# A change to a kernel

A Trainium2 kernel in raw Bass. Each change is traced through the code before it is run; then its result is given, and at the end why.

## The inputs

From the reference program:

~~~python
D_MODEL = 1024
BATCH = 1
SEQ = 256
DEPTH = 2
CTX_LEN = 256
GRID_W = 64
MLA_H = 6
Q_RANK = 256
KV_RANK = 128
NOPE_D = 64
ROPE_D = 32
V_D = 64
QK_D = NOPE_D + ROPE_D
ROPE_BASE = 10000.0
ML_H = 4
ML_D = 96
ML_W = ML_H * ML_D
ML_CONV = 3
ML_CHUNK = 64
NA_H = 4
NA_D = 64
NA_W = NA_H * NA_D
WIN_R = 8
WIN_C = 16
MLA_W = MLA_H * V_D
D_MIX = MLA_W + ML_W + NA_W
SPLIT_SIZES = (Q_RANK, KV_RANK, ROPE_D, ML_W, ML_W, 4 * ML_H, NA_W, NA_W, NA_W)
N_IN = Q_RANK + KV_RANK + ROPE_D + 2 * ML_W + 4 * ML_H + 3 * NA_W
N_EXPERTS = 16
N_GROUPS = 4
EXPERTS_PER_GROUP = N_EXPERTS // N_GROUPS
TOP_K = 2
D_FF_EXPERT = 256
Q_BLOCK = 128
EPS = 1e-6
kernel_name = "hybrid_mla_mlstm_natten_moe_dit"
~~~

The reference program's inputs, by name, type and shape:

~~~text
x: float32 [1, 256, 1024]
c: float32 [1, 1024]
ctx: float32 [1, 256, 1024]
c_ctx: float32 [1024]
w_mod: float32 [2, 1024, 6144]
b_mod: float32 [2, 6144]
norm1_g: float32 [2, 1024]
norm2_g: float32 [2, 1024]
w_in: float32 [2, 1024, 1968]
w_out: float32 [2, 1024, 1024]
mla_qnorm_g: float32 [2, 256]
mla_w_uq: float32 [2, 256, 576]
mla_kvnorm_g: float32 [2, 128]
mla_w_ukv: float32 [2, 128, 768]
mla_q_g: float32 [2, 96]
mla_k_g: float32 [2, 96]
ml_conv_w: float32 [2, 3, 384]
ml_conv_b: float32 [2, 384]
ml_w_q: float32 [2, 4, 96, 96]
ml_w_k: float32 [2, 4, 96, 96]
ml_w_v: float32 [2, 4, 96, 96]
ml_gate_b: float32 [2, 16]
ml_norm_g: float32 [2, 384]
ml_skip: float32 [2, 384]
na_q_g: float32 [2, 64]
na_k_g: float32 [2, 64]
na_rpb: float32 [2, 4, 15, 31]
router_w: float32 [1024, 16]
router_b: float32 [16]
moe_w1: float32 [2, 16, 1024, 256]
moe_w3: float32 [2, 16, 1024, 256]
moe_w2: float32 [2, 16, 256, 1024]
~~~

## The kernel

This version passes the check below. Parts that the changes do not touch are left out, as marked.

~~~python
from contextlib import ExitStack
import numpy as np
import concourse.bass as bass
from concourse import mybir
F32 = mybir.dt.float32
U32 = mybir.dt.uint32
ALU = mybir.AluOpType
ACT = mybir.ActivationFunctionType
AX = mybir.AxisListType
P = 128
D = 1024
KD = D // P
DEPTH = 2
L = 256
T = 4
TOK = T * P
EPS = 1e-6
Q_RANK, KV_RANK, ROPE_D, NOPE_D, V_D = 256, 128, 32, 64, 64
QK_D = NOPE_D + ROPE_D
MLA_H = 6
ML_H, ML_D = 4, 96
ML_W = ML_H * ML_D
ML_C = ML_W // 128
BLOCKS = [(0, 0), (1, 0), (1, 1), (2, 1), (2, 2), (3, 2)]
def blocks_of(h):
    return [(i, c) for i, (hh, c) in enumerate(BLOCKS) if hh == h]
NA_H, NA_D = 4, 64
NA_W = NA_H * NA_D
GRID = 64
WIN_R, WIN_C = 8, 16
ROWS = L // GRID
N_E, N_G, FF = 16, 4, 256
OFF_Q = 0
OFF_U = Q_RANK + KV_RANK + ROPE_D
OFF_Z = OFF_U + ML_W
OFF_G = OFF_Z + ML_W
OFF_NQ = OFF_G + 4 * ML_H
OFF_NK = OFF_NQ + NA_W
N_IN = OFF_NK + 2 * NA_W
CAP = P
SEATS = (P, P // 2)
DIRECT = 2
NOWHERE = 65536.0
NEG = -1e30
BIG = 1e30
PA, PG, PNQ, PNK, PNV = 0, OFF_U, OFF_U + 16, OFF_U + 16 + NA_W, OFF_U + 16 + 2 * NA_W
PW = OFF_U + 16 + 3 * NA_W
CHUNK = {"A": (OFF_Q, OFF_U, PA), "B": (OFF_G, 16 + NA_W, PG), "C": (OFF_NK, 2 * NA_W, PNK)}
def tiles_q(l):
    return [0, 1, 2, 3] if l < DEPTH - 1 else [2, 3]
def allowed(d, t, j):
    if t // 2 != j // 2:
        return t >= 2
    return j <= t if d == 0 else j >= t
def runs(l, d, j, diagonal):
    ts = [t for t in tiles_q(l) if allowed(d, t, j) and (diagonal or t != j)]
    out = []
    for t in ts:
        if out and out[-1][1] == t:
            out[-1][1] = t + 1
        else:
            out.append([t, t + 1])
    return out
def rounds(l):
    if l < DEPTH - 1:
        return [(e,) for e in range(N_E)]
    return [(e, e + N_E // 2) for e in range(N_E // 2)]
def w2_after(l, e):
    if l < DEPTH - 1:
        return [e]
    half = N_E // 2
    if e == 0:
        return [0, half, 1, half + 1, 2, half + 2]
    return [e - half, e] if e >= half + 3 else []
def grid_block(l, d, j, t):
    at = [(jj, tt) for jj in range(T) for tt in tiles_q(l) if allowed(d, tt, jj)]
    return at.index((j, t))
def layer_of(s):
    return s[2] if s[0] in ("S", "ET", "RS", "PV", "OM") else s[1]
def p_cols(s):
    _, l, w, t = s
    c, n = CHUNK[w][2], CHUNK[w][1]
    if t not in tiles_q(l):
        if w == "A":
            return Q_RANK, n - Q_RANK
        if w == "B":
            return PG, 16
    return c, n
def keys_of(s):
    return TOK if s[3] >= 2 else L
def qkT_jobs(s):
    return [s + (w, i) for w in ("q", "k") if w == "k" or s[2] in tiles_q(s[1]) for i in (0, 1)]
PACK_DMAS = DEPTH * 9
PARAM_DMAS = DEPTH * 5 + 3
MODS = 12
MOD_FIRST = 4
MLN_MODS = (2, 2)
def weight_pieces():
    out = []
    out += [("modk", 0, i) for i in range(MOD_FIRST)]
    for l in range(DEPTH):
        out += [("w_u", l), ("w_B", l), ("w_A", l), ("w_C", l), ("w_z", l)]
        out += late_mods(l)
        out += [("wo_a", l), ("wo_b", l)]
        out += [("w13", l, e) for es in rounds(l) for e in es]
    return out
def late_mods(l):
    return [("mod", l, i) for i in range(MOD_FIRST, MODS)] + [("mod", l + 1, i) for i in range(MOD_FIRST)
                                                              if l < DEPTH - 1]
def raw_bank(l, j):
    if l < DEPTH - 1:
        return (j, 0) if j < 2 else (2, (j - 2) * L - L)
    return j // 2, (j % 2) * L - L
def raw_banks(l):
    return raw_bank(l, T - 1)[0] + 1
def spread(steps, fill):
    out, done = [], 0
    for i, st in enumerate(steps):
        out.append(st)
        while done < len(fill) and (done + 1) * len(steps) <= (i + 1) * (len(fill) + 1):
            out += fill[done]
            done += 1
    return out + [x for g in fill[done:] for x in g]
def unit_steps(l, b):
    units = [u for u in UNITS if u[0] == b and u[1] == l]
    pairs = [units[i:i + 2] for i in range(0, len(units), 2)]
    s = []
    for i in range(len(pairs) + 2):
        if i < len(pairs):
            s += [("S",) + u for u in pairs[i]]
        if 0 <= i - 1 < len(pairs):
            s += [("ET",) + u for u in pairs[i - 1]] + [("RS",) + pairs[i - 1][1]]
        if 0 <= i - 2:
            s += [("PV",) + pairs[i - 2][1], ("OM",) + pairs[i - 2][1]]
    return s
def merge(x, y):
    n, out, j = len(x), [], 0
    for i, st in enumerate(x):
        out.append(st)
        while j < len(y) and j * n < (i + 1) * len(y):
            out.append(y[j])
            j += 1
    return out + y[j:]
def make_schedule():
    s = []
    for l in range(DEPTH):
        tq = tiles_q(l)
        sq = sorted({t // 2 for t in tq})
# ... lines 149 to 197 left out
        for t in tq:
# ... lines 199 to 204 left out
            if t == 2 and 0 in sq:
                s += [("router", l, 0), ("rT", l, 0)]
            if t == 3 and 0 in sq:
                s += [("oh", l, 0)]
        s += [("h2T", l, t, n) for t in tq if t < 2 for n in (0, 1)]
        s += [("hT", l, 2, 1, kp) for kp in range(4)] + [("router", l, 1), ("rT", l, 1)]
        s += [("h2T", l, t, n) for t in (2, 3) for n in (0, 1)]
        s += [("pfx", l, 1), ("oh", l, 1)]
        s += [("xT", l, 0), ("ab", l, 0), ("xT", l, 1), ("slots", l), ("xg", l, 2)]
        nr = len(rounds(l))
        for e in range(nr):
            s += [("ab", l, e + 1)] if e + 1 < nr else []
            s += [("gbc2", l)] if e == 0 else []
            s += [("yT", l, e)]
            s += [("xT", l, e + 2)] if e + 2 < nr else []
            s += [("y", l, e)]
# ... lines 221 to 230 left out
UNITS = [(b, l, t, h, h == nh - 1) for l in range(DEPTH) for b, nh in ((1, NA_H), (0, MLA_H))
         for t in tiles_q(l) for h in range(nh)]
UNIT_AT = {u: i for i, u in enumerate(UNITS)}
def build(nc, a):
    pieces = weight_pieces()
    piece_at = {p: i for i, p in enumerate(pieces)}
    SLOTS = 3
    schedule = make_schedule()
    home, before, last_in = [], [], {}
# ... lines 240 to 249 left out
    RING = 6
    jobs = []
    last_job_of_piece = {}
    def add(key, piece=None):
        jobs.append(key)
        if piece is not None:
            last_job_of_piece[piece] = key
    for st in schedule:
# ... lines 258 to 276 left out
        elif k in ("gT", "cols", "iota"):
# ... lines 278 to 306 left out
        elif k in ("S", "ET"):
# ... lines 308 to 316 left out
                last_job_of_piece[(p, l)] = st
        elif k in ("router", "rT", "h2T", "pfx"):
            add(st)
        elif k == "xT":
            add(st + (0,))
            add(st + (1,))
        elif k == "gbc2":
# ... lines 324 to 337 left out
    job_at = {k: i for i, k in enumerate(jobs)}
# ... lines 339 to 344 left out
    with ctx:
        def sb(name, cols, parts=P):
            return ctx.enter_context(nc.sbuf_tensor(name, [parts, cols], F32))
        def sem(name):
            return ctx.enter_context(nc.semaphore(name))
        bank = [ctx.enter_context(nc.psum_tensor(f"bank{i}", [P, 512], F32)) for i in range(8)]
        def view(reg, off, *shape, parts=P):
            n = int(np.prod(shape))
            ap = reg[0:parts, off:off + n]
            if len(shape) == 2:
                return ap.rearrange("p (a b) -> p a b", a=shape[0])
            if len(shape) == 3:
                return ap.rearrange("p (a b c) -> p a b c", a=shape[0], b=shape[1])
            return ap
        X = sb("X", T * D)
        Xv = view(X, 0, T, D)
        WORK = sb("WORK", 4096)
        XS = view(WORK, 0, T, D)
        H = sb("H", 4608)
        HT = view(H, 0, KD, TOK)
        MLAT = view(H, 0, 3, TOK)
        HS = view(H, 0, T, ML_W)
        MLT = view(H, 1536, ML_C, TOK)
        NAT = view(H, 3584, 2, TOK)
        NAT_ = view(H, 3584, 2 * TOK)
        PR = sb("PROJ", T * PW)
        PRv = view(PR, 0, T, PW)
        M = sb("BRANCH", 9984)
        UT = view(M, 0, ML_C, TOK)
        MQ = view(M, 0, ML_H, TOK, parts=ML_D)
        ZS = view(M, 2048, ML_C, TOK)
        UC = view(M, 4096, ML_C, TOK)
        MK = view(M, 6144, ML_H, TOK, parts=ML_D)
        MV = view(M, 8192, T, ML_H, 97)
        CT = view(M, 0, 3, TOK)
        QTM = [view(M, 1536 + 576 * i, MLA_H, QK_D) for i in (0, 1)]
        KTM = [view(M, 2688 + 576 * i, MLA_H, QK_D) for i in (0, 1)]
        QT = view(M, 3840, MLA_H, TOK, parts=QK_D)
        KT = view(M, 6912, MLA_H, TOK, parts=QK_D)
        VV = PRv[:, :, 0:MLA_H * V_D].rearrange("p t (h e) -> p t h e", h=MLA_H)
        XG = [view(M, 1024 * i, D) for i in (0, 1, 2)]
        OH = [view(M, 3072 + 64 * k, T * N_E) for k in (0, 1)]
        PICK = view(M, 3328, T * N_E)
        PROD = view(M, 3392, T * N_E)
        ASSIGN = view(M, 3456, T * N_E)
        TABS = view(M, 3520, N_E, 4)
        SLOTF = view(M, 3584, 2 * T)
        ACC = view(M, 0, T, D)
        GB = view(M, 4096, 2, D)
        HID = [view(M, 6144 + 256 * i, FF) for i in (0, 1)]
        RROW = view(M, 6144, TOK, parts=N_E)
        HIDT = [view(M, 6656 + 256 * i, 2, P) for i in (0, 1)]
        TH = [view(M, 7168 + 256 * i, FF) for i in (0, 1)]
        YT = view(M, 7680, 512)
        YO = [view(M, 7680 + 1024 * i, D) for i in (0, 1)]
        SEND = [[view(M, 8704 + P * (T * r + t), P) for t in range(T)] for r in range(DIRECT)]
        N_R = sb("NA", 4096)
        XGT = [view(N_R, 1024 * i, KD, P) for i in (0, 1)]
        NQT = view(N_R, 0, 2, TOK)
        NKT = view(N_R, 1024, 2, TOK)
        BIAS = view(N_R, 2048, 2, NA_H, L)
        RINGW = sb("RINGW", SLOTS * 4096)
        W2R = sb("W2R", 2 * 2048)
        MROW = [W2R[:, 3072 + 512 * i:3584 + 512 * i] for i in (0, 1)]
        NEGMU = sb("NEGMU", 2 * TOK, ML_H)
        NEGMUv = view(NEGMU, 0, 2, TOK, parts=ML_H)
        ROW = view(WORK, 0, 4, TOK, parts=ML_H)
        GEM = view(WORK, 2048, 4, TOK, parts=ML_H)
        GRIDB = [view(WORK, 1280 * i, 1280) for i in range(3)]
        E_ = [[view(WORK, 512 * i, TOK) for i in (0, 1)] + [view(r, 512 * i, TOK) for i in (0, 1)] for r in (N_R, H)]
        PT = [[view(WORK, 1024 + 512 * i, 4, P) for i in (0, 1)] + x for x in (
            [view(N_R, 1024 + 512 * i, 4, P) for i in (0, 1)], [view(H, 1024, 4, P), view(W2R, 0, 4, P)])]
        SQN = view(M, 6144, 512)
        SQC = view(M, 6656, 384)
        SQU = [view(WORK, 2432 + 576 * i, MLA_H, QK_D) for i in (0, 1)]
        SWAP = [view(WORK, 3584 + 192 * i, MLA_H, ROPE_D) for i in (0, 1)]
        IDENT = sb("IDENT", P)
        PACK = M[:, 9984 - 3 * P:9984]
        COLS = sb("COLS", 3 * P)
        MODC = sb("MODC", DEPTH * 96)
        MODv = [view(MODC, 96 * l, 48, 2) for l in range(DEPTH)]
        AMOD = sb("AMOD", DEPTH * 32)
        AMv = [view(AMOD, 32 * l, 2, KD, 2) for l in range(DEPTH)]
        CS = sb("CS", 16)
        CSZ = sb("CSZ", KD * 32)
        CSZv = view(CSZ, 0, KD, 32)
        INCL = sb("INCL", P)[:, :]
        IOTA = sb("IOTA", P)
        SEAT = sb("SEAT", DIRECT * 2 * T)
        ROPE = sb("ROPE", 2 * 2 * ROPE_D + 16 + 8 * T)
        RANK = ROPE[:, 2 * 2 * ROPE_D:2 * 2 * ROPE_D + 16]
        ENT = view(ROPE, 2 * 2 * ROPE_D + 16, T, 2, 4)
        ROv = view(ROPE, 0, 2, 2, ROPE_D)
        BC = sb("BC", 2 * 352 + 16)
        GEMC = sb("GEMC", 4 * T * ML_H)
        GC = view(GEMC, 0, 4, T, ML_H)
        ST = sb("ST", 256)
        PAD = sb("PAD", 128, 56)
        RWT = sb("RWT", KD * N_E)
        RW = view(RWT, 0, KD, N_E)
        WVT = sb("WVT", 6 * ML_D)
        GATE = sb("GATE", T * N_E)
        GATEv = view(GATE, 0, T, N_E)
        RT = sb("RT", 448)
        LASTC = sb("LASTC", 16)
        IDX = ctx.enter_context(nc.sbuf_tensor("IDX", [P, 2 * T + 2 * N_E + 1], U32))
        SLOTU = IDX[:, 0:2 * T]
        TOKU = IDX[:, 2 * T:2 * T + N_E]
        PAIRU = IDX[:, 2 * T + N_E:2 * T + 2 * N_E]
        OVER = IDX[:, 2 * T + 2 * N_E:2 * T + 2 * N_E + 1]
# ... lines 455 to 463 left out
        SHIFT = 2 * GRID + 1
        BROW = GRID * SHIFT
        scratch = nc.dram_tensor("bias_rows", [2 * NA_H * 7, BROW], F32, kind="Internal").ap()
        h2_rows = nc.dram_tensor("h2_rows", [TOK, D], F32, kind="Internal").ap()
        slots = [nc.dram_tensor(f"slots_{l}", [CAP * N_E, 4], F32, kind="Internal").ap() for l in range(DEPTH)]
        pairs = nc.dram_tensor("pairs", [2 * TOK, D], F32, kind="Internal").ap()
# ... lines 470 to 530 left out
        route_ready = sem("route_ready")
        slots_stored = sem("slots_stored")
        slots_loaded = sem("slots_loaded")
        index_ready = sem("index_ready")
        iota_ready = sem("iota_ready")
        send_ready = sem("send_ready")
        xg_loaded = [sem(f"xg_loaded_{i}") for i in range(3)]
        ys_stored = [sem(f"ys_stored_{i}") for i in range(2)]
        pair_loaded = [sem(f"pair_loaded_{i}") for i in range(T)]
        dn = [{w: sem(f"dense_{w}_{l}") for w in ("loaded", "ab", "tanh", "half", "hid", "T", "ht", "y", "acc",
                                                 "zero", "gate", "stored")} for l in range(DEPTH)]
        dve_step = sem("dve_step")
        act_step = sem("act_step")
        pool_step = sem("pool_step")
        block = ctx.enter_context(nc.Block())
        def bank_of(key):
            return bank[job_at[key] % RING]
        def full_of(key):
            n = job_at[key]
            return full[n % RING], n // RING + 1
        def free_of(key):
            n = job_at[key]
            return free[n % RING], n // RING + 1
        def slot(p):
            h = home[piece_at[p]]
            return WORK[:, :] if h == SLOTS else M[:, 0:4096] if h > SLOTS else RINGW[:, 4096 * h:4096 * (h + 1)]
        def loaded(p):
            i = piece_at[p]
            return slot_loaded[home[i]], 16 * loads_upto[i]
# ... lines 560 to 562 left out
        for i, p in enumerate(pieces):
            seen[home[i]] += parts_of.get(p[0], 1)
            loads_upto.append(seen[home[i]])
        def tick(eng, s):
            eng.sem_inc(s, 1)
        rstd_keys = []
# ... lines 569 to 576 left out
        def order(kind):
            return {s: i + 1 for i, s in enumerate(x for x in schedule if x[0] == kind)}
# ... lines 579 to 581 left out
        OM_n, pfx_n = order("OM"), order("pfx")
# ... lines 583 to 585 left out
        send_n = lambda l, st, r: sum(len(tiles_q(m)) // 2 for m in range(l)) * DIRECT + (
            len(tiles_q(l)) // 2 - 2 + st) * DIRECT + r + 1
        xg_home, xg_used = {}, [0] * 3
        for m in range(DEPTH):
            for r in range(DIRECT, len(rounds(m))):
                xg_used[r % 3] += 1
                xg_home[(m, r)] = (r % 3, xg_used[r % 3])
        expert_n = lambda l, e: l * N_E + e
        expert_key = lambda n: (n // N_E, n % N_E)
        resid_at, c = {}, 0
# ... lines 596 to 599 left out
        def resid_for(s):
            return resid_at[("wo", s[1], s[3])] if s[2] == 2 else resid_at[("moe_out", s[1] - 1, s[3])]
        def mpv_before(s):
            g = grid_key[grid_n[s] - 3]
            return pv_at[("mpv",) + g[1:]]
        def grid(l, h, d, j, t0, t1):
            o = P * grid_block(l, d, j, t0)
            return GRIDB[grid_n[("mgrid", l, h, d)] % 3][:, o:o + (t1 - t0) * P]
        def two_diagonals(l, h, d, t):
            a_, b_ = grid(l, h, d, t, t, t + 1), grid(l, h, d, t + 1, t + 1, t + 2)
            return bass.AP(tensor=a_.tensor, offset=a_.offset,
                           ap=[list(a_.ap[0]), [b_.offset - a_.offset, 2], [1, P]])
        def pairs_upto(s, i):
            per = [len(tiles_q(m)) // 2 for m in range(DEPTH)]
            before = sum(per[k[1]] for k in grid_key.values() if grid_n[k] < grid_n[s])
            return before + i + 1
        def less_mean(h):
            return ST[:, 232 + 4 * (h % 2):236 + 4 * (h % 2)]
        def spread_sum(h):
            return ST[:, 240 + 4 * (h % 2):244 + 4 * (h % 2)]
        def h2_row(l, t):
            return XS[:, t, :] if l < DEPTH - 1 else XG[t - 2]
        def conv_tmp(s):
            return WORK[:, 512 * (s[2] % 2):512 * (s[2] % 2) + TOK]
        def ssq_cols(s):
            o = 176 + 2 * (ssq_at[s] % 4)
            return ST[:, o:o + 2]
        def exps(u):
            return E_[UNITS[u][0]][u % 4]
        def turned(u):
            return PT[UNITS[u][0]][u % 4]
        def pair_at(u):
            return pv_at[("PV",) + UNITS[u | 1]]
        def sums_turned(key):
            o = 160 + 2 * (OM_n[("OM",) + key[1:]] % 4)
            return ST[:, o:o + 2]
        def neg_max(u):
            return ST[:, 192 + u % 4:193 + u % 4]
        def exp_sums(u, n):
            o = 200 + 2 * (u // 2 % 8) + u % 2
            return ST[:, o:o + n]
        def stat(n, w=16):
            return ST[:, 16 * (n % 4):16 * (n % 4) + w], ST[:, 64 + 16 * (n % 4):64 + 16 * (n % 4) + w]
        POOL_HALF = RT[:, 432:448]
        CIN = RT[0:16, 0:P]
        def rstd_width(s):
            if s[0] == "norm":
                return 1
            if s[0] == "mln2":
                return len(tiles_q(s[1]))
            if s[0] == "cnorm":
                return 2
            return 12 if s[0] == "uqk" else 8
        SMALL_PARTS = 3 * len(BLOCKS) + 2
        def small_views(l):
            s = W2R
            wq = s[:, 0:576].rearrange("p (b e) -> p b e", b=6)
            wk = s[:, 576:1152].rearrange("p (b e) -> p b e", b=6)
            wv = WVT[:, :].rearrange("p (b e) -> p b e", b=6)
            uq = s[:, 1152:2304].rearrange("p (k n) -> p k n", k=2)
            ukv = s[:, 2304:3072]
            return wq, wk, wv, uq, ukv
# ... lines 662 to 671 left out
        def _(sp):
            def load_mod(p, done):
                c = 512 * p[2]
                sp.dma_start(slot(p).rearrange("p (k n) -> p k n", k=KD),
                             a["w_mod"][p[1]].rearrange("(k p) n -> p k n", p=P)[:, :, c:c + 512]).then_inc(done, 16)
            def load_w2(l, e):
                b, _ = w2_home[(l, e)]
                sp.dma_start(W2B[b].rearrange("p (k n) -> p k n", k=2),
                             a["moe_w2"][l, e].rearrange("(k p) n -> p k n", p=P)).then_inc(w2_loaded[b], 16)
            def dense_weights(l):
                nt = len(tiles_q(l))
                sp.wait_ge(route_ready, pfx_n[("pfx", l, 1)])
                over = sp.value_load(OVER[0:1, :])
                with sp.If(over > 0):
                    sp.wait_ge(*full_of(("y", l, len(rounds(l)) - 1, 1)))
                    with sp.Fori(0, N_E) as e:
                        sp.wait_ge(dn[l]["acc"], e * nt + 1)
                        w13 = RINGW[:, 0:4096].rearrange("p (k n) -> p k n", k=KD)
                        w2 = RINGW[:, 4096:6144].rearrange("p (k n) -> p k n", k=2)
                        sp.dma_start(w13[:, :, 0:FF], a["moe_w1"][l][e].rearrange("(k p) f -> p k f", p=P)).then_inc(
                            dn[l]["loaded"], 16)
                        sp.dma_start(w13[:, :, FF:2 * FF],
                                     a["moe_w3"][l][e].rearrange("(k p) f -> p k f", p=P)).then_inc(
                            dn[l]["loaded"], 16)
                        sp.dma_start(w2, a["moe_w2"][l][e].rearrange("(k p) n -> p k n", p=P)).then_inc(
                            dn[l]["loaded"], 16)
                    sp.wait_ge(dn[l]["acc"], N_E * nt + 1)
                    n = expert_n(l, len(rounds(l)))
                    sp.wait_ge(ys_stored[0], 16 * ((n + 1) // 2))
                    sp.wait_ge(ys_stored[1], 16 * (n // 2))
                    for t in tiles_q(l):
                        sp.dma_start(pairs[t * P:(t + 1) * P, :], ACC[:, t, :]).then_inc(dn[l]["stored"], 16)
                        sp.dma_start(pairs[TOK + t * P:TOK + (t + 1) * P, :], XS[:, t, :]).then_inc(
                            dn[l]["stored"], 16)
                    sp.wait_ge(dn[l]["stored"], 32 * nt)
# ... lines 707 to 778 left out
        def w2_of(l, e):
            b, n = w2_home[(l, e)]
            return W2B[b].rearrange("p (k n) -> p k n", k=2), w2_loaded[b], 16 * n
        @block.gpsimd
        def _(pool):
            step = [0]
            def link(ins):
                step[0] += 1
                ins.then_inc(pool_step, 1)
                pool.wait_ge(pool_step, step[0])
# ... lines 789 to 841 left out
            for s in schedule:
# ... lines 843 to 848 left out
                if k == "gates":
                    if l == 0:
                        link(pool.memset(WVT[:, :], 0.0))
                    else:
                        pool.wait_ge(*full_of(("y", l - 1, len(rounds(l - 1)) - 1, 1)))
                    pool.memset(W2R[:, 0:1152], 0.0).then_inc(small_zero, 1)
                    if l == 0:
                        prepare_dram()
                    if l:
                        pool.wait_ge(nmax_ready, max(UNIT_AT[u] for u in UNITS if u[1] == l - 1) + 1)
                    load_bias(l)
                elif k == "mgrid":
# ... lines 861 to 867 left out
                elif k == "pfx":
                    pool.wait_ge(route_ready, pfx_n[s])
                    for t in (2 * s[2], 2 * s[2] + 1):
                        for c in (0, 1):
                            pool.indirect_dma_start(
                                slots[l], bass.IndirectOffsetOnAxis(ap=SLOTU[:, 2 * t + c:2 * t + c + 1], axis=0),
                                ENT[:, t, c, :], None, bounds_check=CAP * N_E - 1, oob_is_err=False).then_inc(
                                slots_stored, 16)
                elif k == "slots":
                    pool.wait_ge(slots_stored, 32 * sum(len(tiles_q(m)) for m in range(l + 1)))
                    nr = len(rounds(l))
                    pool.dma_start(TABS[:, 0:nr, :], slots[l][0:P * nr, :].rearrange("(p e) c -> p e c", e=nr)).then_inc(
                        slots_loaded, 16)
                elif k == "xg":
# ... lines 882 to 884 left out
                    if e == DIRECT:
                        pool.wait_ge(index_ready, l + 1)
                        pool.wait_ge(h2_stored, 16 * sum(len(tiles_q(m)) for m in range(l + 1)))
                    if e >= 3:
                        pool.wait_ge(*full_of(("xT", l, max(e - 3, DIRECT - 1), 1)))
                    pool.indirect_dma_start(XG[b], None, h2_rows,
                                            bass.IndirectOffsetOnAxis(ap=TOKU[:, e:e + 1], axis=0),
                                            bounds_check=TOK - 1, oob_is_err=False).then_inc(xg_loaded[b], 16)
                elif k == "ys":
                    e = s[2]
# ... lines 895 to 897 left out
                    pool.indirect_dma_start(pairs, bass.IndirectOffsetOnAxis(ap=PAIRU[:, e:e + 1], axis=0),
                                            YO[n % 2], None, bounds_check=2 * TOK - 1, oob_is_err=False).then_inc(
                        ys_stored[n % 2], 16)
        @block.scalar
        def _(act):
            step = [0]
            def link(ins):
                step[0] += 1
                ins.then_inc(act_step, 1)
                act.wait_ge(act_step, step[0])
# ... lines 908 to 911 left out
            def pack(r0, r1, c, n, src):
                act.dma_start(PACK[r0:r1, c:c + n], src).then_inc(pack_loaded, 16)
# ... lines 914 to 924 left out
            act.wait_ge(cond_full, 1)
            act.activation(RT[:, 128:144], bank[7][:, 0:16], ACT.Tanh, scale=0.5).then_inc(csilu_ready, 1)
            for s in schedule:
                k, l = s[0], layer_of(s)
# ... lines 929 to 1176 left out
        def _(pe):
            def open_bank(key):
                n = job_at[key]
                if n >= RING:
                    pe.wait_ge(free[n % RING], n // RING)
            def flip(out, in_):
                k = in_.shape[0]
                return pe.transpose(out, in_, IDENT[0:k, 0:k])
            def open_acc(key):
                n = acc_at[key]
                if n >= 2:
                    pe.wait_ge(acc_free, n - 1)
                return bank[6 + n % 2]
# ... lines 1190 to 1193 left out
            for s in schedule:
# ... lines 1195 to 1474 left out
                elif k == "router":
                    st = s[2]
                    open_bank(s)
                    for kp in range(4):
                        pe.wait_ge(*free_of(("hT", l, 2, st, kp)))
                    for kk in range(KD):
                        ins = pe.matmul(bank_of(s)[0:N_E, 0:L], RW[:, kk, :], HT[:, kk, st * L:(st + 1) * L],
                                        start=kk == 0, stop=kk == KD - 1)
                    ins.then_inc(full_of(s)[0], 1)
                elif k == "rT":
                    open_bank(s)
                    pe.wait_ge(*free_of(("router",) + s[1:]))
                    for i in (0, 1):
                        ins = flip(bank_of(s)[:, 16 * i:16 * i + 16], RROW[:, i * P:(i + 1) * P])
# ... lines 1489 to 1493 left out
                        ins = flip(bank_of(s)[:, c * P:(c + 1) * P], HT[:, 4 * n + c, t * P:(t + 1) * P])
                    ins.then_inc(full_of(s)[0], 1)
                elif k == "pfx":
                    open_bank(s)
                    pe.wait_ge(assign_ready, pfx_n[s])
                    ones = RANK[:, 15:16].broadcast_to([P, P])
                    tiles = [t for t in tq if t < 2 * s[2] + 2]
                    for i in (0, 1):
                        out = bank_of(s)[:, 16 * i:16 * i + 16]
                        before = [t for t in tiles if t < 2 * s[2] + i]
                        for t in before:
                            pe.matmul(out, ones, ASSIGN[:, 16 * t:16 * t + 16], start=t == before[0], stop=False)
                        t = 2 * s[2] + i
                        pe.matmul(out, INCL, ASSIGN[:, 16 * t:16 * t + 16], start=not before, stop=True)
                    for t in tiles:
                        ins = pe.matmul(bank_of(s)[:, 64:80], ones, ASSIGN[:, 16 * t:16 * t + 16],
                                        start=t == tiles[0], stop=t == tiles[-1])
                    ins.then_inc(full_of(s)[0], 1)
                elif k == "iota":
                    open_bank(s)
                    pe.wait_ge(params_loaded, 16 * PARAM_DMAS)
                    pe.matmul(bank_of(s)[:, 0:P], ENT[:, 0, 0, 0:1].broadcast_to([P, P]), IDENT[:, :], start=True,
                              stop=True, is_transpose=True).then_inc(full_of(s)[0], 1)
                elif k == "xT" and s[2] < DIRECT:
                    r = s[2]
                    for t in tq:
                        for n in (0, 1):
                            pe.wait_ge(*free_of(("h2T", l, t, n)))
                    pe.wait_ge(send_ready, send_n(l, 1, r))
                    for i in (0, 1):
                        open_bank(s + (i,))
                        for c in range(4):
                            o = (4 * i + c) * P
                            for t in tq:
                                ins = pe.matmul(bank_of(s + (i,))[:, c * P:(c + 1) * P], h2_row(l, t)[:, o:o + P], SEND[r][t],
                                                start=t == tq[0], stop=t == tq[-1])
                        ins.then_inc(full_of(s + (i,))[0], 1)
                elif k == "xT":
                    b, n = xg_home[(l, s[2])]
                    pe.wait_ge(xg_loaded[b], 16 * n)
# ... lines 1534 to 1539 left out
                elif k == "ab":
# ... lines 1541 to 1543 left out
                    for x in rounds(l)[e]:
                        pe.wait_ge(*loaded(("w13", l, x)))
                    pe.wait_ge(*free_of(("xT", l, e, 0)))
                    pe.wait_ge(*free_of(("xT", l, e, 1)))
                    for kk in range(KD):
                        for i, x in enumerate(rounds(l)[e]):
# ... lines 1550 to 1609 left out
        def _(dve):
            step = [0]
            def link(ins):
                step[0] += 1
                ins.then_inc(dve_step, 1)
                dve.wait_ge(dve_step, step[0])
# ... lines 1616 to 1627 left out
            def rstd(s, n):
                w = rstd_width(s)
                m, r = stat(rstd_at[s])
                return m[:, 0:w], r[:, 0:w]
            def of_tiles(ap, t):
                return ap[:, 16 * t:16 * t + 32].rearrange("p (t e) -> p t e", e=16)
            def bcast(ap, n):
                return ap.unsqueeze(2).broadcast_to([ap.shape[0], ap.shape[1], n])
            for s in schedule:
# ... lines 1637 to 1722 left out
                    def nat(ap, d):
                        return ap if d == 0 else ap.rearrange("p (s t) -> p s t", s=2)[:, :, ::-1]
                    def plain(ap, d):
                        return ap if d == 0 else ap.rearrange("p (s t) -> p s t", s=2)
# ... lines 1727 to 1906 left out
                    def each(op):
                        for x in both[:-1]:
                            op(*x)
                        link(op(*both[-1]))
# ... lines 1911 to 1920 left out
                        def swapped(x_, rr, g_, sw):
                            x4 = x_[:, :, NOPE_D:].rearrange("p h (a b c) -> p h a b c", a=2, b=2)
                            s5 = sw.rearrange("p h (a b c) -> p h a b c", a=2, b=2)
                            for b_ in (0, 1):
                                sb_ = sin[:, :, b_, :].unsqueeze(1).broadcast_to([P, MLA_H, 2, 8])
                                o = dve.tensor_tensor(s5[:, :, :, b_, :], x4[:, :, :, 1 - b_, :], sb_, ALU.mult)
                            return o
# ... lines 1928 to 2015 left out
                elif k == "rT":
# ... lines 2017 to 2033 left out
                    link(dve.tensor_reduce(gs, pr, AX.X, ALU.max))
                    g3 = gs.rearrange("p (t g) -> p t g", g=4)
                    mx = RT[:, 240:240 + nt]
                    def first_max(v3, m_, out3, wts, width):
                        link(dve.tensor_reduce(m_, v3, AX.X, ALU.max))
                        link(dve.tensor_tensor(out3, v3, bcast(m_, width), ALU.is_equal))
                        link(dve.tensor_tensor(out3, out3, wts, ALU.mult))
                        link(dve.tensor_reduce(m_, out3, AX.X, ALU.max))
                        link(dve.tensor_tensor(out3, out3, bcast(m_, width), ALU.is_equal))
                    wt16 = RANK.unsqueeze(1).broadcast_to([P, nt, 16])
                    wt4 = RANK[:, 12:16].unsqueeze(1).broadcast_to([P, nt, 4])
                    ing = RT[:, 244:244 + ng].rearrange("p (t g) -> p t g", g=4)
                    first_max(g3, mx, ing, wt4, 4)
                    off = RT[:, 260:260 + ng]
                    link(dve.tensor_scalar(off, RT[:, 244:244 + ng], -1.0, BIG, ALU.add, ALU.mult))
                    link(dve.tensor_tensor(s4, s4, bcast(off, 4), ALU.add))
                    oh0, oh1, gt, prod = of_tiles(OH[0], t0), of_tiles(OH[1], t0), of_tiles(RT[:, 280:], 0), of_tiles(
                        PROD, 0)
                    first_max(s3, mx, oh0, wt16, 16)
                    link(dve.scalar_tensor_tensor(s3, oh0, -4.0 * BIG, s3, ALU.mult, ALU.add))
                    first_max(s3, mx, oh1, wt16, 16)
                    dve.tensor_tensor(of_tiles(ASSIGN, t0), oh0, oh1, ALU.add).then_inc(assign_ready, 1)
                    dve.wait_ge(assign_ready, pfx_n[("pfx",) + s[1:]])
                    link(dve.tensor_tensor(gt, of_tiles(ASSIGN, t0), a3, ALU.mult))
                    link(dve.tensor_reduce(mx, gt, AX.X, ALU.add))
# ... lines 2059 to 2065 left out
                elif k == "pfx":
                    t0 = 2 * s[2]
                    dve.wait_ge(*full_of(s))
                    bk = bank_of(s)
                    prod, pick, most = of_tiles(PROD, 0), of_tiles(PICK, 0), RT[:, 240:241]
                    less = RANK if l < DEPTH - 1 else LASTC[:, :]
                    link(dve.scalar_tensor_tensor(pick, of_tiles(bk, 0), float(len(rounds(l))),
                                                  less.unsqueeze(1).broadcast_to([P, 2, 16]), ALU.mult, ALU.subtract))
                    link(dve.tensor_reduce(most, bk[:, 64:80], AX.X, ALU.max))
                    tick(dve, free_of(s)[0])
                    for c in (0, 1):
                        link(dve.tensor_tensor(prod, of_tiles(OH[c], t0), pick, ALU.mult))
                        link(dve.tensor_reduce(SLOTF.rearrange("p (t c) -> p t c", c=2)[:, t0:t0 + 2, c], prod, AX.X,
                                               ALU.add))
                    if s[2]:
                        link(dve.tensor_scalar(OVER, most, float(SEATS[l]), None, ALU.is_gt))
                    dve.tensor_copy(SLOTU[:, 2 * t0:2 * t0 + 4], SLOTF[:, 2 * t0:2 * t0 + 4]).then_inc(route_ready, 1)
                elif k == "iota":
                    dve.wait_ge(*full_of(s))
                    dve.tensor_copy(IOTA[:, :], bank_of(s)[:, 0:P]).then_inc(iota_ready, 1)
                    dve.wait_ge(iota_ready, 1)
                    tick(dve, free_of(s)[0])
                elif k == "oh":
                    t0, nr = 2 * s[2], len(rounds(l))
                    seat = lambda r, t, c: SEAT[:, 2 * T * r + 2 * t + c:2 * T * r + 2 * t + c + 1]
                    dve.wait_ge(route_ready, pfx_n[("pfx",) + s[1:]])
                    for r in range(DIRECT):
                        link(dve.tensor_scalar(SEAT[:, 2 * T * r + 2 * t0:2 * T * r + 2 * t0 + 4],
                                               SLOTF[:, 2 * t0:2 * t0 + 4], -float(r), 1.0 / nr, ALU.add, ALU.mult))
                    for r in range(DIRECT):
# ... lines 2096 to 2098 left out
                        for t in (t0, t0 + 1):
                            ins = dve.scalar_tensor_tensor(SEND[r][t], IOTA[:, :], seat(r, t, 1), SEND[r][t],
                                                           ALU.is_equal, ALU.add)
                        ins.then_inc(send_ready, 1)
                elif k == "slots":
                    dve.wait_ge(slots_loaded, 16 * (l + 1))
                    dve.tensor_copy(TOKU, TABS[:, :, 0])
                    dve.tensor_copy(PAIRU, TABS[:, :, 2]).then_inc(index_ready, 1)
                elif k == "xT":
                    n = expert_n(l, s[2])
                    dve.wait_ge(*full_of(s + (0,)))
                    if n >= 2:
                        dve.wait_ge(*full_of(("ab",) + expert_key(n - 2)))
                    dve.tensor_copy(XGT[n % 2][:, 0:4, :].rearrange("p k t -> p (k t)"),
                                    bank_of(s + (0,))[:, :]).then_inc(free_of(s + (0,))[0], 1)
                elif k == "ab":
# ... lines 2115 to 2121 left out
                    if e < DIRECT:
                        dve.tensor_tensor(HID[n % 2], HID[n % 2], bk[:, FF:2 * FF], ALU.mult).then_inc(hid_ready, 1)
                    else:
                        dve.scalar_tensor_tensor(HID[n % 2], HID[n % 2], TABS[:, e, 1:2], bk[:, FF:2 * FF],
# ... lines 2126 to 2188 left out
INPUTS = ["x", "c", "ctx", "c_ctx", "w_mod", "b_mod", "norm1_g", "norm2_g", "w_in", "w_out", "mla_qnorm_g",
# ... lines 2190 to 2192 left out
def shape_constants():
# ... lines 2194 to 2202 left out
    rank = np.tile(np.arange(16, 0, -1, dtype=np.float32), (P, 1))
# ... lines 2204 to 2210 left out
def kernel(**inputs):
# ... lines 2212 to 2219 left out
    for name, v in data.items():
        arrays[f"in_{name}"] = v
        aps[name] = nc.dram_tensor(f"in_{name}", v.shape, _mybir.dt.from_np(v.dtype), kind="ExternalInput").ap()
    aps["out"] = nc.dram_tensor("out_x", (1, L, D), F32, kind="ExternalOutput").ap()
# ... lines 2224 to 2227 left out
~~~

## The check

Each version is built for the chip and then run in the instruction-level simulator with its race detector on. The run must end, and the outputs must be finite and agree with the reference within bounds. A version can fail by a data race, a semaphore race, a deadlock, NaN or inf, wrong values, a read of memory that it has not written, or a refusal by the build. The simulator fills memory that was never written with NaN and refuses most reads of bytes that still belong to an earlier tile. The race detector takes semaphore waits and drains, with what follows from them, as order. Queue order serves between TensorE's matmuls and transposes, except in the row-tile case below; on another engine it does not order a compute instruction's write after an earlier compute instruction's read, whatever the distance. It also counts as data races, when nothing orders them, two engines on one PSUM bank and 32-partition quadrant, reads included; two matmuls from different row tiles of one tiling mode into one bank and quadrant; and two Pool instructions in which different Q7 cores both read or both write the same 16 partitions, the cores being counted from each operand's start partition. A wait on an engine's compute instruction covers its earlier compute instructions. Most reads of SBUF or PSUM bytes last written under another tensor's name are refused, padding included.

## Change 1, to the kernel above

~~~diff
--- before.py
+++ after.py
@@ -39,7 +39,7 @@
 N_IN = OFF_NK + 2 * NA_W
 CAP = P
 SEATS = (P, P // 2)
-DIRECT = 2
+DIRECT = 1
 NOWHERE = 65536.0
 NEG = -1e30
 BIG = 1e30
@@ -207,14 +207,17 @@
             if t == 3 and 0 in sq:
                 s += [("oh", l, 0)]
         s += [("h2T", l, t, n) for t in tq if t < 2 for n in (0, 1)]
-        s += [("hT", l, 2, 1, kp) for kp in range(4)] + [("router", l, 1), ("rT", l, 1)]
-        s += [("h2T", l, t, n) for t in (2, 3) for n in (0, 1)]
-        s += [("pfx", l, 1), ("oh", l, 1)]
-        s += [("xT", l, 0), ("ab", l, 0), ("xT", l, 1), ("slots", l), ("xg", l, 2)]
+        early = 0 in sq
+        s += [("hT", l, 2, 1, kp) for kp in range(4)] + ([("xTe", l, 0)] if early else [])
+        s += [("router", l, 1), ("rT", l, 1)]
+        s += [("h2T", l, t, n) for t in (2, 3) for n in (0, 1)] + ([("xTe", l, 1)] if early else [])
+        s += [("pfx", l, 1), ("oh", l, 1), ("tot", l)]
+        s += [("xT", l, 0), ("slots", l), ("xg", l, 1), ("xg", l, 2), ("ab", l, 0)]
+        s += [("yT", l, 0), ("xT", l, 1), ("y", l, 0), ("xg", l, 3), ("ys", l, 0)]
+        s += [("ab", l, 1), ("gbc2", l), ("xT", l, 2)]
         nr = len(rounds(l))
-        for e in range(nr):
+        for e in range(1, nr):
             s += [("ab", l, e + 1)] if e + 1 < nr else []
-            s += [("gbc2", l)] if e == 0 else []
             s += [("yT", l, e)]
             s += [("xT", l, e + 2)] if e + 2 < nr else []
             s += [("y", l, e)]
@@ -317,7 +320,9 @@
                 last_job_of_piece[(p, l)] = st
         elif k in ("router", "rT", "h2T", "pfx"):
             add(st)
-        elif k == "xT":
+            if k == "pfx" and st[2]:
+                add(("tot", l))
+        elif k == "xT" and st[2] >= DIRECT:
             add(st + (0,))
             add(st + (1,))
         elif k == "gbc2":
@@ -534,6 +539,9 @@
         index_ready = sem("index_ready")
         iota_ready = sem("iota_ready")
         send_ready = sem("send_ready")
+        over_ready = sem("over_ready")
+        sent_full = [sem(f"sent_full_{i}") for i in range(2)]
+        sent_free = [sem(f"sent_free_{i}") for i in range(2)]
         xg_loaded = [sem(f"xg_loaded_{i}") for i in range(3)]
         ys_stored = [sem(f"ys_stored_{i}") for i in range(2)]
         pair_loaded = [sem(f"pair_loaded_{i}") for i in range(T)]
@@ -543,12 +551,18 @@
         act_step = sem("act_step")
         pool_step = sem("pool_step")
         block = ctx.enter_context(nc.Block())
+        def sent(key):
+            return key[0] == "xT" and key[2] < DIRECT
         def bank_of(key):
-            return bank[job_at[key] % RING]
+            return bank[RING + key[3]] if sent(key) else bank[job_at[key] % RING]
         def full_of(key):
+            if sent(key):
+                return sent_full[key[3]], key[1] + 1
             n = job_at[key]
             return full[n % RING], n // RING + 1
         def free_of(key):
+            if sent(key):
+                return sent_free[key[3]], key[1] + 1
             n = job_at[key]
             return free[n % RING], n // RING + 1
         def slot(p):
@@ -588,8 +602,8 @@
         xg_home, xg_used = {}, [0] * 3
         for m in range(DEPTH):
             for r in range(DIRECT, len(rounds(m))):
-                xg_used[r % 3] += 1
-                xg_home[(m, r)] = (r % 3, xg_used[r % 3])
+                xg_used[(r + 1) % 3] += 1
+                xg_home[(m, r)] = ((r + 1) % 3, xg_used[(r + 1) % 3])
         expert_n = lambda l, e: l * N_E + e
         expert_key = lambda n: (n // N_E, n % N_E)
         resid_at, c = {}, 0
@@ -680,7 +694,7 @@
                              a["moe_w2"][l, e].rearrange("(k p) n -> p k n", p=P)).then_inc(w2_loaded[b], 16)
             def dense_weights(l):
                 nt = len(tiles_q(l))
-                sp.wait_ge(route_ready, pfx_n[("pfx", l, 1)])
+                sp.wait_ge(over_ready, l + 1)
                 over = sp.value_load(OVER[0:1, :])
                 with sp.If(over > 0):
                     sp.wait_ge(*full_of(("y", l, len(rounds(l)) - 1, 1)))
@@ -885,8 +899,8 @@
                     if e == DIRECT:
                         pool.wait_ge(index_ready, l + 1)
                         pool.wait_ge(h2_stored, 16 * sum(len(tiles_q(m)) for m in range(l + 1)))
-                    if e >= 3:
-                        pool.wait_ge(*full_of(("xT", l, max(e - 3, DIRECT - 1), 1)))
+                    if e >= 2:
+                        pool.wait_ge(*full_of(("xT", l, max(e - 3, 0), 1)))
                     pool.indirect_dma_start(XG[b], None, h2_rows,
                                             bass.IndirectOffsetOnAxis(ap=TOKU[:, e:e + 1], axis=0),
                                             bounds_check=TOK - 1, oob_is_err=False).then_inc(xg_loaded[b], 16)
@@ -1494,40 +1508,45 @@
                         ins = flip(bank_of(s)[:, c * P:(c + 1) * P], HT[:, 4 * n + c, t * P:(t + 1) * P])
                     ins.then_inc(full_of(s)[0], 1)
                 elif k == "pfx":
+                    ones = RANK[:, 15:16].broadcast_to([P, P])
+                    early, t = [x for x in tq if x < 2 * s[2]], 2 * s[2]
+                    of = lambda x, n=1: ASSIGN[:, 16 * x:16 * x + 16 * n]
                     open_bank(s)
+                    for x in early:
+                        pe.matmul(bank_of(s)[:, 0:32].rearrange("p (i e) -> p i e", i=2), ones,
+                                  of(x).unsqueeze(1).broadcast_to([P, 2, 16]), start=x == early[0], stop=False)
+                    if s[2]:
+                        open_bank(("tot", l))
+                        for x in early:
+                            pe.matmul(bank_of(("tot", l))[:, 0:16], ones, of(x), start=x == early[0], stop=False)
                     pe.wait_ge(assign_ready, pfx_n[s])
-                    ones = RANK[:, 15:16].broadcast_to([P, P])
-                    tiles = [t for t in tq if t < 2 * s[2] + 2]
-                    for i in (0, 1):
-                        out = bank_of(s)[:, 16 * i:16 * i + 16]
-                        before = [t for t in tiles if t < 2 * s[2] + i]
-                        for t in before:
-                            pe.matmul(out, ones, ASSIGN[:, 16 * t:16 * t + 16], start=t == before[0], stop=False)
-                        t = 2 * s[2] + i
-                        pe.matmul(out, INCL, ASSIGN[:, 16 * t:16 * t + 16], start=not before, stop=True)
-                    for t in tiles:
-                        ins = pe.matmul(bank_of(s)[:, 64:80], ones, ASSIGN[:, 16 * t:16 * t + 16],
-                                        start=t == tiles[0], stop=t == tiles[-1])
-                    ins.then_inc(full_of(s)[0], 1)
+                    pe.matmul(bank_of(s)[:, 0:32], INCL, of(t, 2), start=not early, stop=False)
+                    pe.matmul(bank_of(s)[:, 16:32], ones, of(t), start=False, stop=True).then_inc(full_of(s)[0], 1)
+                    if s[2]:
+                        pe.matmul(bank_of(("tot", l))[:, 0:16], ones, of(t), start=not early, stop=False)
+                        pe.matmul(bank_of(("tot", l))[:, 0:16], ones, of(t + 1), start=False, stop=True).then_inc(
+                            full_of(("tot", l))[0], 1)
                 elif k == "iota":
                     open_bank(s)
                     pe.wait_ge(params_loaded, 16 * PARAM_DMAS)
                     pe.matmul(bank_of(s)[:, 0:P], ENT[:, 0, 0, 0:1].broadcast_to([P, P]), IDENT[:, :], start=True,
                               stop=True, is_transpose=True).then_inc(full_of(s)[0], 1)
-                elif k == "xT" and s[2] < DIRECT:
-                    r = s[2]
-                    for t in tq:
+                elif k == "xTe" or (k == "xT" and s[2] < DIRECT):
+                    st = 0 if k == "xTe" else 1
+                    ts = [t for t in tq if t // 2 == st]
+                    for t in ts:
                         for n in (0, 1):
                             pe.wait_ge(*free_of(("h2T", l, t, n)))
-                    pe.wait_ge(send_ready, send_n(l, 1, r))
-                    for i in (0, 1):
-                        open_bank(s + (i,))
+                    pe.wait_ge(send_ready, send_n(l, st, 0))
+                    for i in (0, 1) if st else s[2:]:
+                        key = ("xT", l, 0, i)
                         for c in range(4):
                             o = (4 * i + c) * P
-                            for t in tq:
-                                ins = pe.matmul(bank_of(s + (i,))[:, c * P:(c + 1) * P], h2_row(l, t)[:, o:o + P], SEND[r][t],
-                                                start=t == tq[0], stop=t == tq[-1])
-                        ins.then_inc(full_of(s + (i,))[0], 1)
+                            for t in ts:
+                                ins = pe.matmul(bank_of(key)[:, c * P:(c + 1) * P], h2_row(l, t)[:, o:o + P], SEND[0][t],
+                                                start=c == 0 and t == tq[0], stop=c == 3 and t == tq[-1])
+                        if st:
+                            ins.then_inc(full_of(key)[0], 1)
                 elif k == "xT":
                     b, n = xg_home[(l, s[2])]
                     pe.wait_ge(xg_loaded[b], 16 * n)
@@ -2034,19 +2053,17 @@
                     link(dve.tensor_reduce(gs, pr, AX.X, ALU.max))
                     g3 = gs.rearrange("p (t g) -> p t g", g=4)
                     mx = RT[:, 240:240 + nt]
-                    def first_max(v3, m_, out3, wts, width):
+                    def first_max(v3, m_, out3, wts, width, op=ALU.is_equal):
                         link(dve.tensor_reduce(m_, v3, AX.X, ALU.max))
                         link(dve.tensor_tensor(out3, v3, bcast(m_, width), ALU.is_equal))
                         link(dve.tensor_tensor(out3, out3, wts, ALU.mult))
                         link(dve.tensor_reduce(m_, out3, AX.X, ALU.max))
-                        link(dve.tensor_tensor(out3, out3, bcast(m_, width), ALU.is_equal))
+                        link(dve.tensor_tensor(out3, out3, bcast(m_, width), op))
                     wt16 = RANK.unsqueeze(1).broadcast_to([P, nt, 16])
                     wt4 = RANK[:, 12:16].unsqueeze(1).broadcast_to([P, nt, 4])
                     ing = RT[:, 244:244 + ng].rearrange("p (t g) -> p t g", g=4)
-                    first_max(g3, mx, ing, wt4, 4)
-                    off = RT[:, 260:260 + ng]
-                    link(dve.tensor_scalar(off, RT[:, 244:244 + ng], -1.0, BIG, ALU.add, ALU.mult))
-                    link(dve.tensor_tensor(s4, s4, bcast(off, 4), ALU.add))
+                    first_max(g3, mx, ing, wt4, 4, ALU.not_equal)
+                    link(dve.scalar_tensor_tensor(s4, bcast(RT[:, 244:244 + ng], 4), -BIG, s4, ALU.mult, ALU.add))
                     oh0, oh1, gt, prod = of_tiles(OH[0], t0), of_tiles(OH[1], t0), of_tiles(RT[:, 280:], 0), of_tiles(
                         PROD, 0)
                     first_max(s3, mx, oh0, wt16, 16)
@@ -2067,19 +2084,24 @@
                     t0 = 2 * s[2]
                     dve.wait_ge(*full_of(s))
                     bk = bank_of(s)
-                    prod, pick, most = of_tiles(PROD, 0), of_tiles(PICK, 0), RT[:, 240:241]
+                    pick = PICK[:, 0:32]
                     less = RANK if l < DEPTH - 1 else LASTC[:, :]
-                    link(dve.scalar_tensor_tensor(pick, of_tiles(bk, 0), float(len(rounds(l))),
+                    link(dve.scalar_tensor_tensor(of_tiles(PICK, 0), of_tiles(bk, 0), float(len(rounds(l))),
                                                   less.unsqueeze(1).broadcast_to([P, 2, 16]), ALU.mult, ALU.subtract))
-                    link(dve.tensor_reduce(most, bk[:, 64:80], AX.X, ALU.max))
                     tick(dve, free_of(s)[0])
-                    for c in (0, 1):
-                        link(dve.tensor_tensor(prod, of_tiles(OH[c], t0), pick, ALU.mult))
-                        link(dve.tensor_reduce(SLOTF.rearrange("p (t c) -> p t c", c=2)[:, t0:t0 + 2, c], prod, AX.X,
-                                               ALU.add))
-                    if s[2]:
-                        link(dve.tensor_scalar(OVER, most, float(SEATS[l]), None, ALU.is_gt))
+                    both = M[:, 3072:3200].rearrange("p (c x) -> p c x", c=2)[:, :, 16 * t0:16 * t0 + 32]
+                    prod = PROD.rearrange("p (c x) -> p c x", c=2)
+                    link(dve.tensor_tensor(prod, both, pick.unsqueeze(1).broadcast_to([P, 2, 32]), ALU.mult))
+                    link(dve.tensor_reduce(SLOTF[:, 2 * t0:2 * t0 + 4].rearrange("p (t c) -> p c t", c=2),
+                                           prod.rearrange("p c (t e) -> p c t e", e=16), AX.X, ALU.add))
                     dve.tensor_copy(SLOTU[:, 2 * t0:2 * t0 + 4], SLOTF[:, 2 * t0:2 * t0 + 4]).then_inc(route_ready, 1)
+                elif k == "tot":
+                    most = RT[:, 240:241]
+                    dve.wait_ge(*full_of(s))
+                    link(dve.tensor_reduce(most, bank_of(s)[:, 0:16], AX.X, ALU.max))
+                    tick(dve, free_of(s)[0])
+                    dve.tensor_scalar(OVER, most, float(SEATS[l]), None, ALU.is_gt).then_inc(over_ready, 1)
+                    dve.wait_ge(over_ready, l + 1)
                 elif k == "iota":
                     dve.wait_ge(*full_of(s))
                     dve.tensor_copy(IOTA[:, :], bank_of(s)[:, 0:P]).then_inc(iota_ready, 1)
~~~

### Trace

Step 1. The hunks in order.
- `DIRECT = 1` alters SEND, SEAT, `send_n` and the gathered rounds.
- Schedule: adds `xTe`, `tot` and `xg 1`; puts `slots` before `ab 0`, and `y 0` before `ab 1` and `gbc2`.
- Jobs: adds `tot`; drops direct `xT` from the ring.
- Semaphores: `over_ready`, `sent_full[2]`, `sent_free[2]`.
- `bank_of`, `full_of`, `free_of`: direct `xT` moves to banks 6 and 7.
- `xg_home` becomes `(r + 1) % 3`.
- SP waits on `over_ready`.
- Pool `xg` waits from e >= 2 on `xT max(e-3, 0)`.
- PE `pfx` splits into two banks; direct `xT` splits by tile pair with a single start per bank.
- DVE `rT`: `not_equal` and one fused add. DVE `pfx` merges both choices; `tot` writes OVER.

Step 2. SEND. `SEND[0][t]` is M 8704 to 9216, and YO[1] is M 8704:9728. YO[1] is first needed by y 1, behind xT 0 in the PE order and the evictions that `ab` waits for. `send_n` gives 1 for (l=0, st=0), 0+(0+1)*1+1 = 2 for (0,1), and 2+0+1 = 3 for (1,1). DVE increments once per `oh`: 1, 2, 3. The counts agree.

Step 3. Banks 6 and 7. Can an accumulator from `open_acc` still be read when `xTe 0` writes bank 6? There is no `acc_free` wait in the `xTe` branch itself. The hT transposes of tiles 2 and 3 precede it on PE, and they need the normed rows, which need the residual that reads the wo result. The norm and wo lines are left out; the data dependence supplies the order. On the other side, the next `open_acc` is in layer 1, after PE has passed `pe.wait_ge(*free_of(("xT", l, e, 0)))` and its twin in `ab 0`. Those now mean `sent_free >= l+1`, one increment per layer from each evicting engine. The ACT eviction is left out, but the DVE one uses `free_of(...)[0]`.

Step 4. Written bits in those banks. Layer 0: `xTe 0` starts only at c=0, t=0, which clears the bits of the whole 2 KiB bank over the four quadrants (the Trainium skill's PSUM page). Tile 1 then adds on c=0. For c=1 to 3, tile 0 finds clear bits and overwrites, and tile 1 adds. At st=1, ts=[2,3] has no t equal to `tq[0]`=0, so everything adds. Layer 1: tq=[2,3], start at c=0, t=2, with the same pattern. Nothing else opens these banks between in the printed lines. Stop is set only on the last matmul, and the same page says `last_mm` has no effect. Sums are right.

Step 5. `xTe` inputs. `for i in (0, 1) if st else s[2:]` gives i=0, then i=1. XS tiles 0 and 1 are covered by `free_of(h2T)` for t=0 and 1, SEND by `send_ready >= 1`. `oh 0` and those h2T steps stand earlier in the schedule, so no cycle forms.

Step 6. `pfx` counts. For s[2]=1, l=0: early=[0,1] goes to both 16-column halves with one start; INCL covers tiles 2 and 3; `ones` adds tile 2 to 16:32. The old `before` for i=1 was [0,1,2], so it matches. For s[2]=0 or l=1, early is empty, INCL starts over 0:32, and the last matmul adds. The early reads of ASSIGN 0 and 1 lie behind the previous `pfx` wait on `assign_ready`. The total is 0+1+2+3 (or 2+3), with its start on its first matmul.

Step 7. Ring for `tot`. Jobs before are router, rT, four h2T, pfx, tot. pfx reopens router's bank and tot reopens rT's. Both are freed by work that does not need `pfx 1`. PE opens pfx then tot, in job order. DVE frees tot after `oh`; the job six later is in round 0 or 1 and comes later on both engines. No deadlock. The generic job walk is partly left out.

Step 8. XG slots. e=1 goes to XG[2], e=2 to XG[0], e=3 to XG[1], e=4 to XG[2]. In layer 1, XG[0] and XG[1] hold h2 rows. Could the gather of e=2 overwrite them under PE or the store to DRAM? It waits `full_of(("xT", l, 0, 1))`, the last PE read, and `h2_stored` was awaited at e=1. e=4 waits xT 1 and e=5 waits xT 2, the former holders. Last, e=15 goes to XG[1] and waits xT 12, whose home is 13%3=1. The first lines of the Pool branch that pick b are left out.

Step 9. `slots` before `ab 0`. DVE waits `slots_loaded`; Pool's load waits only `slots_stored`, after the pfx scatters. `TOKU` is written before `index_ready`, and the gather of e=1 waits it. `ab 1` now reads `TABS[:, 1, 1:2]` after that DVE wait. XGT: xT 2 waits ab 0, which precedes it.

Step 10. `y 0` now precedes `gbc2`. Does y read GB unwritten? The y eviction is left out. GB holds two rows of D, and one expert's seats mix tokens of both streams, so a per-stream row cannot be applied to a seat-major tile; it belongs in the per-tile output. Nothing printed contradicts this.

Step 11. OVER. SP waits `over_ready >= l+1`, incremented by the write itself. Other engines' reads are left out; anything after the last round follows DVE work that comes after `tot`, where DVE awaits `over_ready`.

Step 12. DVE arithmetic. `M[:, 3072:3200]` as (2, 64) is exactly OH[0] and OH[1]; the slice 16*t0 to +32 selects the pair of tiles. PROD has 64 columns for 2x32 and ends at 3456, where ASSIGN begins. The output `p (t c) -> p c t` has shape [P,2,2], like the reduction over e. Each write is linked before its read. In `rT`, `not_equal` gives 1 for unchosen groups, and times -BIG that equals the old (ing-1)*BIG. Chosen groups add 0.

Step 13. Weighing. No printed line gives a fault. The riskiest new access is `xTe` writing bank 6 without an `acc_free` wait of its own, closed by the dependence of hT on tiles 2 and 3 and by the `free_of` waits in `ab`. The residual risk lies in omitted users of banks 6 and 7, of GB, and of the Pool slot index. The forecast is a pass.

Verdict before the run: it passes the check (chance of passing: 79 in 100).

### Result

The version passed the check. It also gave the right result on a Trainium2 chip.

## Why change 1 passed

A near version deadlocked:

~~~text
DeadlockException: Deadlock detected!
simulate(): machine quiescent with 7 timeline(s) still parked — deadlock:
  Core 0: PE waits for ACT, ACT waits for PE.
  The program has branches, so an instruction said to be still to come may never run.
  Core 0: PE is stuck at I-4059 (EventSemaphore, just before kernel.py:1544): bank_free_0 (Sem106) is 43 and must be >= 44. ACT I-1573 (Activation, kernel.py:1127) would add 1, but ACT is stuck at it; 56 more instructions would add to it.
[cut]
~~~

From that version to this one:

~~~diff
--- before.py
+++ after.py
@@ -206,8 +206,10 @@
                 s += [("router", l, 0), ("rT", l, 0)]
             if t == 3 and 0 in sq:
-                s += [("oh", l, 0), ("xTe", l)]
+                s += [("oh", l, 0)]
         s += [("h2T", l, t, n) for t in tq if t < 2 for n in (0, 1)]
-        s += [("hT", l, 2, 1, kp) for kp in range(4)] + [("router", l, 1), ("rT", l, 1)]
-        s += [("h2T", l, t, n) for t in (2, 3) for n in (0, 1)]
+        early = 0 in sq
+        s += [("hT", l, 2, 1, kp) for kp in range(4)] + ([("xTe", l, 0)] if early else [])
+        s += [("router", l, 1), ("rT", l, 1)]
+        s += [("h2T", l, t, n) for t in (2, 3) for n in (0, 1)] + ([("xTe", l, 1)] if early else [])
         s += [("pfx", l, 1), ("oh", l, 1), ("tot", l)]
         s += [("xT", l, 0), ("slots", l), ("xg", l, 1), ("xg", l, 2), ("ab", l, 0)]
@@ -1537,5 +1539,5 @@
                             pe.wait_ge(*free_of(("h2T", l, t, n)))
                     pe.wait_ge(send_ready, send_n(l, st, 0))
-                    for i in (0, 1):
+                    for i in (0, 1) if st else s[2:]:
                         key = ("xT", l, 0, i)
                         for c in range(4):
@@ -1543,5 +1545,5 @@
                             for t in ts:
                                 ins = pe.matmul(bank_of(key)[:, c * P:(c + 1) * P], h2_row(l, t)[:, o:o + P], SEND[0][t],
-                                                start=t == tq[0], stop=t == tq[-1])
+                                                start=c == 0 and t == tq[0], stop=c == 3 and t == tq[-1])
                         if st:
                             ins.then_inc(full_of(key)[0], 1)
~~~

The place most easily broken is the first early step. At `("xTe", l, 0)` PE executes `pe.wait_ge(*free_of(("h2T", l, t, n)))` for tiles 0 and 1. Those evictions need transposes that the same PE stream must issue first. The passing schedule lists `("h2T", l, t, n) for t in tq if t < 2` before it, and lists the `h2T` steps of tiles 2 and 3 before `("xTe", l, 1)`.

The near version put `("xTe", l)` directly after `("oh", l, 0)`, ahead of the `h2T` steps of tiles 0 and 1. PE then stopped before the first early matmul, with `bank_free_0` at 43 and 44 needed. ACT I-1573, the next instruction that would add to it, was itself stuck waiting for PE. Likely it, or an activation queued behind it, evicts an `h2T` transpose that PE had not issued; the message does not name that transpose. The deciding rule comes from the code and the message: an engine's stream cannot pass a wait whose increment depends on its own later instruction.

The early sums then survive until tiles 2 and 3 arrive, because `start=c == 0 and t == tq[0]` gives one start per bank. The PSUM page of the Trainium skill says a `first_mm` matmul clears the written bits of the whole 2 KiB bank in the quadrants written, so a later start would drop partial sums.

The trace in hindsight. Step 5 decided the case: it set the `h2T` steps and `oh 0` before the first `xTe` and concluded that no cycle forms, which is the order the near version lacked. Step 4 closed the written bits across the split accumulation. The recounts hold: `send_ready` 1, 2 and 3; `tot` six jobs after `rT`; slots 2, 0, 1, 2 for gathers 1 to 4; `PROD` ending at 3456.

Steps 3, 7, 8 and 11 leaned partly on left-out lines, and step 10 inferred that `GB` is not needed in `y 0`. The simulator pass settles those doubts for the simulator. The chip run shows only that its result there was right.

To carry over. When a schedule change moves a matmul step earlier, check that every eviction it waits for belongs to a PE step listed before it in the same stream. When one accumulation is split around other work, check that each bank and quadrant receives only one start.
